# A change to a kernel

A Trainium2 kernel in raw Bass. Each change is traced through the code before it is run; then its result is given, and at the end why.

## The inputs

From the reference program:

~~~python
D_MODEL = 1024
BATCH = 1
SEQ = 256
DEPTH = 1
N_MIXERS = 2
EPS = 1e-5
CONV_WIDTH = 31
CONF_INNER = D_MODEL
SSM_EXPAND = 2
D_INNER = SSM_EXPAND * D_MODEL
SSM_HEAD_DIM = 64
SSM_HEADS = D_INNER // SSM_HEAD_DIM
SSM_GROUPS = 8
SSM_STATE = 128
SSM_CONV = 4
SSD_CHUNK = 128
SSM_CONV_DIM = D_INNER + 2 * SSM_GROUPS * SSM_STATE
SSM_IN_WIDTH = 2 * D_INNER + 2 * SSM_GROUPS * SSM_STATE + SSM_HEADS
N_EXPERTS = 32
TOP_K = 4
D_FF = D_MODEL
SWIGLU_LIMIT = 7.0
SWIGLU_ALPHA = 1.702
MOE_BLOCK = 256
kernel_name = 'hybrid_conformer_mamba2_moe_adaln'
~~~

The reference program's inputs, by name, type and shape:

~~~text
x: float32 [1, 256, 1024]
c: float32 [1, 1024]
ada_w: float32 [1, 1024, 6144]
ada_b: float32 [1, 6144]
mix_norm_g: float32 [1, 1024]
ffn_norm_g: float32 [1, 1024]
conf_pw1_w: float32 [1, 1024, 2048]
conf_pw1_b: float32 [1, 2048]
conf_dw_w: float32 [1, 31, 1024]
conf_dw_b: float32 [1, 1024]
conf_ln_g: float32 [1, 1024]
conf_ln_b: float32 [1, 1024]
conf_pw2_w: float32 [1, 1024, 1024]
conf_pw2_b: float32 [1, 1024]
ssm_in_w: float32 [0, 1024, 6176]
ssm_conv_w: float32 [0, 4, 4096]
ssm_conv_b: float32 [0, 4096]
ssm_dt_bias: float32 [0, 32]
ssm_a_log: float32 [0, 32]
ssm_d: float32 [0, 32]
ssm_norm_g: float32 [0, 2048]
ssm_out_w: float32 [0, 2048, 1024]
router_w: float32 [1, 1024, 32]
router_b: float32 [1, 32]
exp_w1: float32 [1, 32, 1024, 2048]
exp_b1: float32 [1, 32, 2048]
exp_w2: float32 [1, 32, 1024, 1024]
exp_b2: float32 [1, 32, 1024]
final_norm_g: float32 [1024]
~~~

## The kernel

This version passes the check below. Parts that the changes do not touch are left out, as marked.

~~~python
from contextlib import ExitStack
import concourse.bass as bass
from concourse import mybir
F32 = mybir.dt.float32
BF16 = mybir.dt.bfloat16
I32 = mybir.dt.int32
U32 = mybir.dt.uint32
ALU = mybir.AluOpType
ACT = mybir.ActivationFunctionType
AX = mybir.AxisListType
P = 128
EPS = 1e-5
# ... lines 13 to 19 stand in the diff
SHIFTS = 4
BLK = 32
def build_trunk(nc, x, c, ada_w, ada_b, mix_g, ffn_g, pw1_w, pw1_b, dw_w, dw_b, ln_g, ln_b,
                pw2_w, pw2_b, router_w, router_b, exp_w1, exp_b1, exp_w2, exp_b2, final_g, out):
    T, D = x.shape[1], x.shape[2]
    E = router_w.shape[2]
    F = exp_w2.shape[2]
    TAPS = dw_w.shape[1]
    PAD = TAPS - 1
    KT = D // P
    TT = T // P
    H = F // 2
    EXTRA = 8
    NCH = 12
# ... lines 34 to 40 left out
    CH_EXP = len(stream)
    assert E == 32 and T == 2 * WIDE and D == 1024 and NCH == RING and CH_EXP % RING == 0
    ctx = ExitStack()
    with ctx:
        def sb(name, shape, dt=F32):
            return ctx.enter_context(nc.sbuf_tensor(name, shape, dt))
        def sem(name):
            return ctx.enter_context(nc.semaphore(name))
# ... lines 49 to 53 left out
        NB = P // BLK
# ... lines 55 to 69 left out
        onehot = sb("onehot", [P, 2, TT, P])
# ... lines 71 to 76 left out
        xg = sb("xg", [P, 2, KT, WIDE])
# ... lines 78 to 80 left out
        actT = sb("actT", [P, 8, P])
# ... lines 82 to 93 left out
        b1s = sb("b1s", [3 * E, 2 * F], BF16)
        b1f = sb("b1f", [E, 2 * F])[:, :]
        b2f = sb("b2f", [P, H])
        g2half = sb("g2half", [P, H])
        g2full = sb("g2full", [P, D])
        rw = sb("rw", [P, KT, E])
        rb = sb("rb", [E, 1])
        ident = sb("ident", [P, P])
        mean_of = sb("mean_of", [P, P])
# ... lines 103 to 110 stand in the diff
        logit = sb("logit", [P, TT, E])
        top = sb("top", [P, TT, 8])
        topi = sb("topi", [P, TT, 8], U32)
# ... lines 114 to 119 left out
        hits, gates4 = (flat[:, at:at + TT * TOP_K * E].rearrange("p (t k e) -> p t k e", t=TT, k=TOP_K)
                        for at in (D, D + TT * TOP_K * E))
        mask = sb("mask", [P, TT, E])
        mask_bf = sb("mask_bf", [P, TT, E], BF16)
        most = sb("most", [P, 1])
# ... lines 125 to 133 stand in the diff
        fin = sb("fin", [P, TT])
# ... lines 135 to 140 stand in the diff
        S_PS = [bank[6:8], bank[4:6]]
        s_x, s_vec, s_dw, s_b1 = sem("x_in"), sem("vec_in"), sem("dw_in"), sem("b1_in")
        s_rw, s_g2b, s_fng, s_out = sem("rw_in"), sem("late_in"), sem("fng_in"), sem("out_done")
        landed = [sem(f"landed{n}") for n in range(RING)]
        used = sem("chunks_used")
        s_const, s_const_v = sem("const_ready"), sem("const_v_ready")
        p_vec, p_dw, p_x, v_vec, v_dw = sem("vec_turned"), sem("dw_turned"), sem("x_turned"), sem("vcol_ready"), sem("dwcol_ready")
        v_xa, v_xv, s_sq, p_st, s_root, s_rstd = (sem(n) for n in
            ("xT_by_act", "xT_by_dve", "squares_ready", "stat_ready", "root_ready", "rstd_ready"))
        s_cact, s_cwide, s_b1f, s_acc_free = sem("cact_ready"), sem("cwide_ready"), sem("b1_split"), sem("acc_free")
        s_row, p_row, s_mod, s_h = sem("modrow_ready"), sem("modrow_turned"), sem("mod_ready"), sem("h_ready")
        s_glu, s_u, s_sv, s_sa, s_tapw, p_taps, s_pad = (sem(n) for n in
            ("glu_ready", "u_ready", "u_shifted_by_dve", "u_shifted_by_act", "tap_weights_ready", "pe_taps_done", "pads_zeroed"))
        s_conv, s_csq, s_stat, s_m2, s_var = (sem(n) for n in
            ("conv_ready", "conv_squared", "sums_ready", "mean_squared", "variance_ready"))
        s_cent, s_silu, s_eye = sem("centred"), sem("silu_ready"), sem("eye_ready")
        s_nrm = sem("ln_normed")
        p_pw2, s_y2, s_x2, s_n2, s_h2 = sem("pw2_done"), sem("y_scaled"), sem("x2_ready"), sem("x2_normed"), sem("h2_ready")
        p_log, s_logT, p_log2, s_logit = sem("logitsT_done"), sem("logT_ready"), sem("logits_done"), sem("logit_ready")
        p_h2, s_hi, s_rest, s_mid, s_lo = sem("h2_turned"), sem("h_hi"), sem("h_rest"), sem("h_mid"), sem("h_lo")
        s_negm, s_prob, s_mask, p_pos, s_tab = sem("negmax_ready"), sem("prob_ready"), sem("mask_ready"), sem("pos_done"), sem("tables_ready")
        s_h2v, s_lov, s_gate, p_gT, s_gT, p_g2, s_b2g, p_b2, p_x2, s_x2c = (sem(n) for n in
            ("h2_ready_dve", "h_lo_dve", "gate_ready", "gate_turned", "gateT_ready", "g2_spread", "b2g_ready", "b2_done", "x2_turned", "x2_copied"))
        dve = sem("vector_steps")
        pool_s = sem("gpsimd_steps")
        sel_ready, xg_done, xg_ready, oT_done, oT_ready = (sem(n) for n in
            ("select_ready", "gathered", "xg_ready", "onehot_turned", "onehotT_ready"))
        g_clamped, sig_ready, act_ready, aT_done, aT_ready = (sem(n) for n in
# ... lines 169 to 175 stand in the diff
        def w_slot(n):
            return ring[:, n % RING, :]
        def chunk_in(n):
            return landed[n % RING], 16 * (n // RING + 1)
# ... lines 180 to 190 stand in the diff
            pw1_v = pw1_w[0].rearrange("(k p) (h n) -> p h k n", p=P, h=2)
            pw2_v = pw2_w[0].rearrange("(k p) n -> p k n", p=P)
            for n, (what, k) in enumerate(stream):
                if n >= RING:
                    sp.wait_ge(used, n - RING + 1)
                dst = w_slot(n)
                if what == "ada":
                    src = ada_w[0, (k % KT) * P:(k % KT + 1) * P, k // KT * 2048:(k // KT + 1) * 2048]
                elif what == "pw1":
                    dst = dst.rearrange("p (h k n) -> p h k n", h=2, k=KT)
                    src = pw1_v[:, :, :, k * P:(k + 1) * P]
                else:
                    dst = dst.rearrange("p (k n) -> p k n", k=KT)
                    src = pw2_v[:, :, k * 256:(k + 1) * 256]
                sp.dma_start(dst, src).then_inc(landed[n % RING], 16)
                if n == RING - 1:
                    sp.dma_start(rw[:, :, :], router_w[0].rearrange("(k p) e -> p k e", p=P)).then_inc(s_rw, 16)
                    sp.dma_start(rb[:, :], router_b[0].rearrange("(e a) -> e a", a=1)).then_inc(s_rw, 16)
                    sp.dma_start(b1f, exp_b1[0]).then_inc(s_b1, 16)
                    sp.dma_start(g2full[:, :], ada_b[0, 5 * D:6 * D].partition_broadcast(P)).then_inc(s_g2b, 16)
                    for g in range(4):
# ... lines 212 to 218 stand in the diff
                    if q < KT:
# ... lines 220 to 234 stand in the diff
            for t in range(TT):
                sp.wait_ge(s_fin, t + 1)
                sp.dma_start(out[0, t * P:(t + 1) * P, :], acc[:, t, :]).then_inc(s_out, 16)
            sp.wait_ge(s_out, 16 * TT)
        @block.gpsimd
        def _(pool):
            n = [0]
            def step(ins):
                n[0] += 1
                ins.then_inc(pool_s, 1)
            pool.memset(dwrow, 0.0).then_inc(s_pad, 1)
            step(pool.memset(ident[:, :], 0.0))
            step(pool.memset(pick[:, :, :], 0.0))
            step(pool.memset(before[:, :], 1.0))
            pool.wait_ge(pool_s, 3)
            pool.affine_select(out=ident[:, :], in_=ident[:, :], compare_op=ALU.not_equal, fill=1.0,
                               base=0, pattern=[[-1, P]], channel_multiplier=1).then_inc(s_const, 1)
            for r in range(2):
                pool.affine_select(out=pick[:, r, :], in_=pick[:, r, :], compare_op=ALU.not_equal, fill=1.0,
# ... lines 254 to 262 stand in the diff
            pool.memset(ushift, 0.0).then_inc(s_pad, 1)
            for b in (0, 2):
# ... lines 265 to 269 left out
        def _(a):
            n = [0]
            def step(ins):
                n[0] += 1
                ins.then_inc(act_s, 1)
                return n[0]
            def row(v, at, k):
                a.dma_start(vrow[at:at + k, :], v.rearrange("(r b) -> r b", b=P)).then_inc(s_vec, 16)
# ... lines 278 to 312 left out
            def modrow_out(g):
                a.wait_ge(used, number["ada", g * KT + KT - 1] + 1)
# ... lines 315 to 335 left out
            for t in range(KT):
                a.wait_ge(used, number["pw1", t] + 1)
# ... lines 338 to 356 left out
            for m in range(KT):
                a.wait_ge(p_pw2, m // 2 + 1) if m % 2 == 0 else a.wait_ge(used, number["pw2", m // 2] + 1)
# ... lines 359 to 390 left out
                a.activation(hsplit[:, 1, t, d0:d0 + 512], rest[b], ACT.Copy).then_inc(s_mid, 1)
            a.wait_ge(s_negm, 1)
# ... lines 393 to 419 stand in the diff
                                 bank[5 - h][:, 0:q * P].rearrange("p (q s) -> p q s", q=q),
# ... lines 421 to 434 stand in the diff
                    item(it, j, ws)
# ... lines 436 to 446 stand in the diff
            for t in range(TT):
                a.wait_ge(s_ssq, t + 1)
                a.activation(fin[:, t:t + 1], ssq[:, t:t + 1], ACT.Sqrt, scale=1.0 / D,
                             bias=eps[:, 0:1]).then_inc(s_fr, 1)
        @block.vector
        def _(v):
            n = [0]
            def step(ins):
                n[0] += 1
                ins.then_inc(dve, 1)
                return n[0]
            def link(ins):
                v.wait_ge(dve, step(ins))
            step(v.memset(ones_bf[:, :], 1.0))
            step(v.memset(mean_of[:, :], 1.0 / D))
            step(v.memset(slot[:, :, :], -1.0))
            step(v.memset(gate[:, :, :], 0.0))
# ... lines 464 to 475 stand in the diff
                v.wait_ge(p_x, b + 3)
                v.tensor_copy(xT[:, 4 + 2 * b:6 + 2 * b, :],
                              bank[4 + b][:, :].rearrange("p (k s) -> p k s", k=2)).then_inc(v_xv, 1)
            v.wait_ge(s_cact, 1)
            v.tensor_copy(cwide[:, :, :], cact[:, :].unsqueeze(2).to_broadcast([P, KT, 32])).then_inc(s_cwide, 1)
# ... lines 481 to 490 left out
            def modulation(g):
                v.wait_ge(p_row, g + 1)
                turned = bank[0][:, :].rearrange("p (q j r) -> p j q r", q=4, j=4)[:, :, :, 0]
                v.tensor_tensor(modcol[:, g, :].rearrange("p (j q) -> p j q", j=4), turned,
                                vcol[:, AB + 16 * g:AB + 16 * g + 16].rearrange("p (j q) -> p j q", j=4),
                                ALU.add).then_inc(s_mod, 1)
# ... lines 497 to 501 left out
            for k in range(KT):
                v.tensor_scalar(hT[:, k, :], hT[:, k, :], a1[:, k:k + 1], modcol[:, 0, k:k + 1],
                                ALU.mult, ALU.add).then_inc(s_h, 1)
# ... lines 505 to 509 left out
            def tap_weights(t):
                if t >= 2:
                    v.wait_ge(p_taps, t - 1)
                at = NB * (t % 4)
                v.tensor_tensor(taps_w[:, t % 2, :, :, :],
                                wcol[:, t // 4, :, at:at + NB].unsqueeze(3).to_broadcast([P, STEPS, NB, BLK]),
                                eye[:, :].unsqueeze(1).unsqueeze(1).to_broadcast([P, STEPS, NB, BLK]),
                                ALU.mult).then_inc(s_tapw, 1)
            def gated(t):
# ... lines 519 to 521 left out
                v.scalar_tensor_tensor(out=ubuf[:, t % 2, :], in0=bank[1 + t % 2][:, 0:T],
                                       scalar=vcol[:, PB1 + t:PB1 + t + 1], in1=glu[:, t % 2, :],
                                       op0=ALU.add, op1=ALU.mult).then_inc(s_u, 1)
# ... lines 525 to 532 left out
            def sums(t):
# ... lines 534 to 538 left out
                else:
                    v.wait_ge(s_stat, t)
                    v.tensor_tensor(stat[:, 0:T], stat[:, 0:T], conv[:, t, :], ALU.add)
                    v.tensor_tensor(stat[:, T:2 * T], stat[:, T:2 * T], csq[:, t % 2, :], ALU.add).then_inc(s_stat, 1)
# ... lines 543 to 564 left out
            for q in range(4):
                v.tensor_tensor(conv[:, 2 * q:2 * q + 2, :], conv[:, 2 * q:2 * q + 2, :],
                                over_tiles(rstd, 2), ALU.mult).then_inc(s_nrm, 1)
# ... lines 568 to 582 left out
            v.tensor_copy(b1s[0:E, :], b1f).then_inc(s_b1f, 1)
            v.wait_ge(s_b1f, 1)
            v.tensor_tensor(r1, b1f, b1s[0:E, :], ALU.subtract).then_inc(s_b1f, 1)
            v.wait_ge(s_b1f, 2)
            v.tensor_copy(b1s[E:2 * E, :], r1).then_inc(s_b1f, 1)
# ... lines 588 to 590 left out
            v.tensor_tensor(b1s[2 * E:3 * E, :], r1, mid, ALU.subtract).then_inc(s_b1f, 1)
            for m in range(KT):
                v.wait_ge(s_y2, m + 1)
                v.tensor_tensor(xT[:, m, :], xT[:, m, :], glu[:, m % 2, :], ALU.add).then_inc(s_x2, 1)
            v.wait_ge(s_x2, KT)
            rstd_out(3)
            for q in range(5):
                if q < 4:
                    v.tensor_tensor(hT[:, 2 * q:2 * q + 2, :], xT[:, 2 * q:2 * q + 2, :],
                                    over_tiles(rstd, 2), ALU.mult).then_inc(s_n2, 1)
                if q:
                    k = 2 * q - 1
                    v.wait_ge(s_n2, q)
                    v.tensor_scalar(hT[:, k, :], hT[:, k, :], a2[:, k:k + 1], modcol[:, 1, 8 + k:9 + k],
                                    ALU.mult, ALU.add).then_inc(s_h2v, 1)
# ... lines 606 to 608 left out
            v.tensor_tensor(b2g, b2f[:, :], g2half[:, :], ALU.mult).then_inc(s_b2g, 1)
            v.wait_ge(p_log, 1)
            v.wait_ge(s_rw, 32)
            v.tensor_scalar(logT[:, :], bank[6][0:E, 0:T], rb[:, 0:1], None, ALU.add).then_inc(s_logT, 1)
# ... lines 613 to 617 left out
            v.tensor_scalar(negm[:, :], top[:, :, 0], -1.0, None, ALU.mult).then_inc(s_negm, 1)
# ... lines 619 to 636 left out
                v.tensor_tensor(hsplit[:, 2, t, d0:d0 + 512], rest[b], hsplit[:, 1, t, d0:d0 + 512],
                                ALU.subtract).then_inc(s_lov, 1)
# ... lines 639 to 668 stand in the diff
            link(v.reciprocal(rp4[:, :], psum4[:, :]))
            for t in range(TT):
                step(v.tensor_scalar(gatek[:, t, :], prob[:, t, :], rp4[:, t:t + 1], None, ALU.mult))
            v.wait_ge(dve, n[0])
            for t in range(TT):
                step(v.tensor_tensor(gates4[:, t, :, :], hits[:, t, :, :],
                                     gatek[:, t, :].unsqueeze(2).to_broadcast([P, TOP_K, E]), ALU.mult))
# ... lines 676 to 683 left out
            def take_b2():
                v.wait_ge(p_b2, 1)
                v.wait_ge(s_x2c, 4)
                for t in range(TT):
                    for r in range(2):
# ... lines 689 to 705 stand in the diff
                    v.wait_ge(u_clamped, i2 + (h + 1))
                    v.wait_ge(g_clamped, i2 + (h + 1))
                    v.scalar_tensor_tensor(out=u_lim[h][:, 0:c], in0=u_lim[h][:, 0:c], scalar=1.0,
                                           in1=g_lim[h][:, 0:c], op0=ALU.add, op1=ALU.mult).then_inc(mid_act, 1)
                for h in range(2):
                    v.wait_ge(mid_act, i2 + (h + 1))
# ... lines 712 to 765 stand in the diff
                    v.tensor_copy(most[:, :], eps[:, :]).then_inc(x_sel, 1)
                    v.wait_ge(x_sel, i + 1)
# ... lines 768 to 771 left out
            for t in range(TT):
# ... lines 773 to 775 left out
                v.scalar_tensor_tensor(out=acc[:, t, :], in0=acc[:, t, :], scalar=frstd[:, t:t + 1], in1=fng,
                                       op0=ALU.mult, op1=ALU.mult).then_inc(s_fin, 1)
# ... lines 778 to 784 stand in the diff
            for k in range(KT):
                for t in range(TT):
                    ins = tr(bank[2 + k // 2][:, (k % 2) * T + t * P:(k % 2) * T + (t + 1) * P],
                             acc[:, t, k * P:(k + 1) * P], ident[:, :])
                if k % 2:
                    ins.then_inc(p_x, 1)
            def mean(b, src, k):
                return mm(bank[b][:, 0:T], mean_of[:, :], src[:, k, :], start=(k == 0), stop=(k == KT - 1))
# ... lines 793 to 798 left out
            def ada(kk):
# ... lines 800 to 807 left out
                ins.then_inc(used, 1)
# ... lines 809 to 836 left out
            for t in range(KT):
# ... lines 838 to 850 left out
                ins.then_inc(used, 1)
# ... lines 852 to 859 left out
            mm(bank[5][:, :], mean_of[:, :], stat, start=True, stop=True).then_inc(p_st, 1)
# ... lines 861 to 877 left out
            second_y.then_inc(used, 1)
            for m in range(2, KT):
# ... lines 880 to 891 left out
                ins.then_inc(used if m % 2 else p_pw2, 1)
# ... lines 893 to 918 left out
            mm(pos[:, 0:E], before[:, :], mask_bf[:, 0, :], start=True, stop=True)
            mm(pos[:, E:2 * E], ones_bf[:, :], mask_bf[:, 0, :], start=True, stop=False)
            mm(pos[:, E:2 * E], before[:, :], mask_bf[:, 1, :], start=False, stop=True)
            mm(pos[:, 2 * E:3 * E], ones_bf[:, :], mask_bf[:, 0, :], start=True, stop=False)
            mm(pos[:, 2 * E:3 * E], ones_bf[:, :], mask_bf[:, 1, :], start=False, stop=True).then_inc(p_pos, 1)
            def turn_onehot(b):
# ... lines 925 to 932 stand in the diff
                        for t in range(TT):
                            ins = mm(bank[4 + k // per][:, k % per * m:(k % per + 1) * m],
# ... lines 935 to 944 stand in the diff
                                     ysb[64 * r:64 * r + 64, 0, :], start=True, stop=True)
                    ins.then_inc(sc_done, 1)
# ... lines 947 to 973 stand in the diff
                for f in range(KT):
# ... lines 975 to 987 stand in the diff
                i, i2, b = it * UNROLL, it * (2 * UNROLL) + 2 * j, j
# ... lines 989 to 1017 stand in the diff
            ins.then_inc(p_gT, 1)
# ... lines 1019 to 1022 left out
            for r in range(2):
                for t in range(TT):
                    g = (2 * r + t) * E
# ... lines 1026 to 1031 stand in the diff
                    item(it, j, ws)
            wl = pe.value_load(wide[0:1, E:E + 1], min_val=0, max_val=1)
            pe.wait_ge(y_ready, E + 1)
# ... lines 1035 to 1058 stand in the diff
def kernel(**inputs):
    import numpy as np
# ... lines 1061 to 1072 left out
~~~

## The check

Each version is built for the chip and then run in the instruction-level simulator with its race detector on. The run must end, and the outputs must be finite and agree with the reference within bounds. A version can fail by a data race, a semaphore race, a deadlock, NaN or inf, wrong values, a read of memory that it has not written, or a refusal by the build. The simulator fills memory that was never written with NaN and refuses most reads of bytes that still belong to an earlier tile.

## Change 1, to the kernel above

~~~diff
--- before.py
+++ after.py
@@ -13,7 +13,8 @@
 LIMIT = 7.0
 ALPHA = 1.702
 TOP_K = 4
-NARROW = 64
+SMALL = 32
+MIDDLE = 64
 WIDE = 128
 RING = 12
 UNROLL = 2
@@ -103,8 +104,9 @@
         ones_bf = sb("ones_bf", [P, P], BF16)
         before = sb("before", [P, P], BF16)
         pick = sb("pick", [P, 2, P])
-        iota_n = sb("iota_n", [P, 2, NARROW])
-        iota_w = sb("iota_w", [P, 2, WIDE])
+        iota_s = sb("iota_s", [P, P // SMALL, SMALL])
+        iota_m = sb("iota_m", [P, P // MIDDLE, MIDDLE])
+        iota_w = sb("iota_w", [P, WIDE])
         iota_e = sb("iota_e", [P, E])
         eps = sb("eps", [P, 1])
         logT = sb("logT", [E, T])
@@ -125,9 +127,18 @@
         over = sb("over", [P, E])
         wide = sb("wide", [P, E + 2], I32)
         extras = sb("extras", [P, 1], I32)
-        slot = sb("slot", [P, TT, E + 1])
-        gate = sb("gate", [P, TT, E + 1])
-        bsel = sb("bsel", [3 * E, E + 1], BF16)
+        slot = sb("slot", [P, TT, E + 2])
+        gate = sb("gate", [P, TT, E + 2])
+        bsel = sb("bsel", [3 * E, E + 2], BF16)
+        extra_n = sb("extra_n", [P, 1])
+        ranked = sb("ranked", [P, E])
+        ranked_e = sb("ranked_e", [P, E], U32)
+        key = sb("key", [P, E])
+        tie = sb("tie", [P, E])
+        seq = sb("seq", [P, E + 2], I32)
+        nexte = sb("nexte", [1, E], I32)
+        xwide = sb("xwide", [1, EXTRA], I32)
+        over2 = sb("over2", [P, E])
         onehot_bf = sb("onehot_bf", [P, 2, TT, WIDE], BF16)
         bias_of = sb("bias_of", [3 * E, 2, WIDE], BF16)
         ssq = sb("ssq", [P, TT])
@@ -135,6 +146,7 @@
         frstd = sb("frstd", [P, TT])
         first = sb("first", [P, E])
         order = sb("order", [P, EXTRA])
+        orderw = sb("orderw", [P, EXTRA])
         eidx = sb("eidx", [1, EXTRA], I32)
         fng = xT[:, 0:4, :].rearrange("p k s -> p (k s)")
         bank = [ctx.enter_context(nc.psum_tensor(f"bank{n}", [P, 512], F32)) for n in range(8)]
@@ -169,7 +181,7 @@
             ("g_clamped", "sigmoid_ready", "act_ready", "act_turned", "actT_ready"))
         y_ready, sc_done, acc_done, u_clamped, mid_act = (sem(n) for n in
             ("y_ready", "scattered", "accumulated", "u_clamped", "glu_product"))
-        x_sp, x_sel = sem("extra_experts"), sem("extra_selected")
+        s_xcol, x_sel, s_seq = sem("extra_columns"), sem("extra_selected"), sem("sequence_ready")
         s_sum, s_ssq, s_fr, s_fin, s_ff = sem("sum_ready"), sem("sumsq_ready"), sem("final_root"), sem("final_scaled"), sem("final_rstd")
         block = ctx.enter_context(nc.Block())
         C0, MG, FG, PB1, DB, LG, LB, PB2, AB = 0, 8, 16, 24, 40, 48, 56, 64, 72
@@ -180,11 +192,20 @@
         def widths(eng, it):
             return [eng.value_load(wide[0:1, bass.ds(it * UNROLL + j, 1)], min_val=0, max_val=1)
                     for j in range(UNROLL + 2)]
-        def either(eng, is_wide, emit):
+        SIZES = [(MIDDLE, WIDE), (SMALL, MIDDLE)]
+        TOPS = E // 2 - 1
+        LATE = TOPS // 2
+        def either(eng, is_wide, sizes, emit):
             with eng.If(is_wide > 0):
-                emit(True)
+                emit(sizes[1])
             with eng.Else():
-                emit(False)
+                emit(sizes[0])
+        def parts(m):
+            return 2 if m == WIDE else P // m
+        def span(m):
+            return D // parts(m)
+        def up_to(m, n, r):
+            return bank[2 * r + n][:, :] if m == WIDE else bank[n][m * r:m * r + m, 0:span(m)]
         @block.sync
         def _(sp):
             sp.dma_start(acc[:, :, :], x[0].rearrange("(t p) d -> p t d", p=P)).then_inc(s_x, 16)
@@ -212,7 +233,7 @@
                         sp.dma_start(b2f[g * E:(g + 1) * E, :],
                                      exp_b2[0, :, g // 2 * H:(g // 2 + 1) * H]).then_inc(s_g2b, 16)
             w1_rows = exp_w1[0].rearrange("e (k p) n -> e k p n", p=P)
-            w2_rows = exp_w2[0].rearrange("e (q a p) n -> e q p a n", p=P, a=2)
+            w2_rows = exp_w2[0].rearrange("e (q p a) n -> e q p (a n)", p=P, a=2)
             def expert(i, e):
                 for q in range(NCH):
                     sp.wait_ge(used, i * NCH + (CH_EXP + q - RING + 1))
@@ -220,15 +241,16 @@
                         dst = w_slot(q)
                         src = w1_rows[bass.ds(e, 1), q, :, :].rearrange("e p n -> (e p) n")
                     else:
-                        dst = w_slot(q).rearrange("p (a n) -> p a n", a=2)
-                        src = w2_rows[bass.ds(e, 1), q - KT, :, :, :].rearrange("e p a n -> (e p) a n")
+                        dst = w_slot(q)
+                        src = w2_rows[bass.ds(e, 1), q - KT, :, :].rearrange("e p n -> (e p) n")
                     sp.dma_start(dst, src).then_inc(landed[q], 16)
-            with sp.Fori(0, E) as e:
-                expert(e, e)
-            sp.wait_ge(s_tab, 1)
+            expert(0, 0)
+            sp.wait_ge(s_seq, 4)
+            with sp.Fori(1, E) as i:
+                e = sp.value_load(nexte[0:1, bass.ds(i, 1)], min_val=0, max_val=E - 1)
+                expert(i, e)
             more = sp.value_load(extras[0:1, 0:1], min_val=0, max_val=EXTRA)
             with sp.If(more > 0):
-                sp.wait_ge(x_sp, 1)
                 with sp.Fori(0, more) as i:
                     e = sp.value_load(eidx[0:1, bass.ds(i, 1)], min_val=0, max_val=E - 1)
                     expert(i + E, e)
@@ -254,9 +276,11 @@
                                    base=-(64 + 32 * r), pattern=[[0, P]], channel_multiplier=1).then_inc(s_const, 1)
             pool.affine_select(out=before[:, :], in_=before[:, :], compare_op=ALU.is_gt, fill=0.0,
                                base=0, pattern=[[1, P]], channel_multiplier=-1).then_inc(s_const, 1)
-            pool.iota(iota_w[:, :, :], pattern=[[WIDE, 2], [1, WIDE]], base=0, channel_multiplier=0,
+            pool.iota(iota_w[:, :], pattern=[[1, WIDE]], base=0, channel_multiplier=0,
                       allow_small_or_imprecise_dtypes=True).then_inc(s_const, 1)
-            pool.iota(iota_n[:, :, :], pattern=[[0, 2], [1, NARROW]], base=0, channel_multiplier=0,
+            pool.iota(iota_m[:, :, :], pattern=[[0, P // MIDDLE], [1, MIDDLE]], base=0, channel_multiplier=0,
+                      allow_small_or_imprecise_dtypes=True).then_inc(s_const, 1)
+            pool.iota(iota_s[:, :, :], pattern=[[0, P // SMALL], [1, SMALL]], base=0, channel_multiplier=0,
                       allow_small_or_imprecise_dtypes=True).then_inc(s_const, 1)
             pool.iota(iota_e[:, :], pattern=[[1, E]], base=0, channel_multiplier=0,
                       allow_small_or_imprecise_dtypes=True).then_inc(s_const, 1)
@@ -393,27 +417,27 @@
             for t in range(TT):
                 a.activation(prob[:, t, :], top[:, t, 0:TOP_K], ACT.Exp, bias=negm[:, t:t + 1],
                              accum_out=psum4[:, t:t + 1]).then_inc(s_prob, 1)
-            def xg_out(cnt, b, w):
+            def xg_out(cnt, b, m):
                 a.wait_ge(xg_done, cnt)
-                if w:
+                if m == WIDE:
                     a.activation(xg[:, b, 0:4, :], bank[4][:, :].rearrange("p (k s) -> p k s", k=4), ACT.Copy)
                     a.activation(xg[:, b, 4:8, :], bank[5][:, :].rearrange("p (k s) -> p k s", k=4),
                                  ACT.Copy).then_inc(xg_ready, 1)
                 else:
-                    a.activation(xg[:, b, :, 0:NARROW], bank[4][:, :].rearrange("p (k s) -> p k s", k=KT),
+                    a.activation(xg[:, b, :, 0:m], bank[4][:, 0:KT * m].rearrange("p (k s) -> p k s", k=KT),
                                  ACT.Copy).then_inc(xg_ready, 1)
             def oT_out(cnt, b):
                 a.wait_ge(oT_done, cnt)
                 a.activation(onehotT[:, b, :, :], bank[6][:, 0:TT * P].rearrange("p (t s) -> p t s", t=TT),
                              ACT.Copy).then_inc(oT_ready, 1)
-            def sigmoids(i2, w):
-                c = H if w else H // 2
+            def sigmoids(i2, m):
+                c = 4 * m
                 for h in range(2):
                     a.wait_ge(g_clamped, i2 + (h + 1))
                     a.activation(act[:, h * c:(h + 1) * c], g_lim[h][:, 0:c], ACT.Sigmoid,
                                  scale=ALPHA).then_inc(sig_ready, 1)
-            def actT_out(i2, w):
-                q = 4 if w else 2
+            def actT_out(i2, m):
+                q = KT * m // WIDE // 2
                 for h in range(2):
                     a.wait_ge(aT_done, i2 + (h + 1))
                     a.activation(actT[:, q * h:q * h + q, :],
@@ -421,14 +445,15 @@
                                  ACT.Copy).then_inc(aT_ready, 1)
             def item(it, j, ws):
                 i, i2 = it * UNROLL, it * (2 * UNROLL) + 2 * j
-                either(a, ws[j + 1], lambda w: sigmoids(i2, w))
-                either(a, ws[j + 2], lambda w: xg_out(i + (j + 2), 1 - j, w))
+                either(a, ws[j + 1], SIZES[j], lambda m: sigmoids(i2, m))
+                either(a, ws[j + 2], SIZES[1 - j], lambda m: xg_out(i + (j + 2), 1 - j, m))
                 oT_out(i + (j + 2), 1 - j)
-                either(a, ws[j + 1], lambda w: actT_out(i2, w))
+                either(a, ws[j + 1], SIZES[j], lambda m: actT_out(i2, m))
             a.wait_ge(s_tab, 1)
             w0 = a.value_load(wide[0:1, 1:2], min_val=0, max_val=1)
             oT_out(1, 0)
-            either(a, w0, lambda w: xg_out(1, 0, w))
+            either(a, w0, SIZES[0], lambda m: xg_out(1, 0, m))
+            a.wait_ge(s_seq, 4)
             with a.Fori(0, E // UNROLL) as it:
                 ws = widths(a, it)
                 for j in range(UNROLL):
@@ -436,11 +461,12 @@
             more = a.value_load(extras[0:1, 0:1], min_val=0, max_val=EXTRA)
             with a.If(more > 0):
                 with a.Fori(0, more) as i:
+                    xw = a.value_load(xwide[0:1, bass.ds(i, 1)], min_val=0, max_val=1)
                     with a.If(i > 0):
                         oT_out(i + (E + 1), 0)
-                        xg_out(i + (E + 1), 0, True)
-                    sigmoids(i * 2 + 2 * E, True)
-                    actT_out(i * 2 + 2 * E, True)
+                        either(a, xw, SIZES[0], lambda m: xg_out(i + (E + 1), 0, m))
+                    either(a, xw, SIZES[0], lambda m: sigmoids(i * 2 + 2 * E, m))
+                    either(a, xw, SIZES[0], lambda m: actT_out(i * 2 + 2 * E, m))
             for t in range(TT):
                 a.wait_ge(s_sum, 1)
                 a.activation(ring[:, t, 0:D], acc[:, t, :], ACT.Square, accum_out=ssq[:, t:t + 1]).then_inc(s_ssq, 1)
@@ -464,12 +490,18 @@
             step(v.memset(bsel[:, :], 0.0))
             v.memset(ysb[:, :, :], 0.0).then_inc(y_ready, 1)
             step(v.memset(wide[:, :], 0))
+            step(v.memset(seq[:, 0:1], 0))
+            step(v.memset(seq[:, 1:2], 1))
+            step(v.memset(seq[:, E + 1:E + 2], E + 1))
             v.memset(eps[:, :], EPS).then_inc(s_const_v, 1)
             v.wait_ge(dve, n[0])
             v.wait_ge(s_const_v, 1)
-            v.wait_ge(s_const, 7)
+            v.wait_ge(s_const, 8)
             for b in range(3):
-                step(v.tensor_copy(bsel[E * b:E * b + E, 0:E], ident[0:E, 0:E]))
+                step(v.tensor_copy(bsel[E * b:E * b + E, 1:E + 1], ident[0:E, 0:E]))
+            step(v.tensor_scalar(tie[:, :], iota_e[:, :], -1.0, float(E - 1), ALU.mult, ALU.add))
+            v.wait_ge(dve, n[0])
+            step(v.memset(tie[:, 0:1], -float(E * E * E)))
             v.tensor_reduce(eye[:, :], ident[:, :].rearrange("p (j c) -> p c j", j=SHIFTS), AX.X, ALU.add
                             ).then_inc(s_eye, 1)
             for b in range(2):
@@ -639,30 +671,30 @@
             rest_of(0)
             rest_of(1)
             v.wait_ge(p_pos, 1)
-            link(v.scalar_tensor_tensor(out=slot[:, :, 0:E], in0=bank[0][:, 0:TT * E].rearrange("p (t e) -> p t e", t=TT),
+            link(v.scalar_tensor_tensor(out=slot[:, :, 1:E + 1], in0=bank[0][:, 0:TT * E].rearrange("p (t e) -> p t e", t=TT),
                                         scalar=1.0, in1=mask[:, :, :], op0=ALU.add, op1=ALU.mult))
-            link(v.tensor_scalar(slot[:, :, 0:E], slot[:, :, 0:E], -1.0, None, ALU.add))
+            link(v.tensor_scalar(slot[:, :, 1:E + 1], slot[:, :, 1:E + 1], -1.0, None, ALU.add))
             counts = bank[0][:, TT * E:TT * E + E]
-            step(v.tensor_scalar(wide[:, 1:E + 1], counts, float(NARROW), None, ALU.is_gt))
-            link(v.tensor_scalar(over[:, :], counts, float(WIDE), None, ALU.is_gt))
-            link(v.tensor_reduce(most[:, :], over[:, :], AX.X, ALU.add))
-            step(v.tensor_scalar(wide[:, E + 1:E + 2], most[:, :], 0.0, None, ALU.is_gt))
-            v.tensor_copy(extras[:, :], most[:, :]).then_inc(s_tab, 1)
+            v.tensor_scalar(wide[:, 1:2], counts[:, 0:1], float(MIDDLE), None, ALU.is_gt).then_inc(s_tab, 1)
+            step(v.scalar_tensor_tensor(out=key[:, :], in0=counts, scalar=float(E), in1=tie[:, :],
+                                        op0=ALU.mult, op1=ALU.add))
+            step(v.tensor_scalar(over[:, :], counts, float(WIDE), None, ALU.is_gt))
+            step(v.tensor_scalar(over2[:, :], counts, float(WIDE + MIDDLE), None, ALU.is_gt))
             rest_of(2)
             rest_of(3)
             v.wait_ge(s_tab, 1)
-            def select(i, b, w, second=0):
-                iota = iota_w[:, second, :] if w else iota_n[:, :, :].rearrange("p a s -> p (a s)")
-                m = WIDE if w else NARROW
+            def select(e, b, m):
+                iota = {SMALL: iota_s[:, :, :].rearrange("p a s -> p (a s)"), WIDE: iota_w[:, :],
+                        MIDDLE: iota_m[:, :, :].rearrange("p a s -> p (a s)")}[m]
                 for t in range(TT):
-                    v.tensor_scalar(onehot[:, b, t, :], iota, slot[:, t, bass.ds(i, 1)], None,
+                    v.tensor_scalar(onehot[:, b, t, :], iota, slot[:, t, bass.ds(e, 1)], None,
                                     ALU.is_equal).then_inc(sel_ready, 1)
-                    v.tensor_scalar(onehot_bf[:, b, t, 0:m], iota[:, 0:m], slot[:, t, bass.ds(i, 1)], None,
+                    v.tensor_scalar(onehot_bf[:, b, t, 0:m], iota[:, 0:m], slot[:, t, bass.ds(e, 1)], None,
                                     ALU.is_equal).then_inc(sel_ready, 1)
-                v.tensor_copy(bias_of[:, b, 0:m], bsel[:, bass.ds(i, 1)].to_broadcast([3 * E, m])
+                v.tensor_copy(bias_of[:, b, 0:m], bsel[:, bass.ds(e, 1)].to_broadcast([3 * E, m])
                               ).then_inc(sel_ready, 1)
             w0 = v.value_load(wide[0:1, 1:2], min_val=0, max_val=1)
-            either(v, w0, lambda w: select(0, 0, w))
+            either(v, w0, SIZES[0], lambda m: select(1, 0, m))
             low(1)
             low(3)
             v.wait_ge(s_prob, TT)
@@ -689,17 +721,18 @@
                         ins = v.tensor_tensor(acc[:, t, r * H:(r + 1) * H], acc[:, t, r * H:(r + 1) * H],
                                               S_PS[t][r][:, :], ALU.add)
                 ins.then_inc(acc_done, 1)
-            def accumulate(i2, i, t):
+            def accumulate(i2, at, t):
                 v.wait_ge(sc_done, i2 + t + 1)
                 for r in range(2):
                     ins = v.scalar_tensor_tensor(out=acc[:, t, r * H:(r + 1) * H], in0=S_PS[t][r][:, :],
-                                                 scalar=gate[:, t, bass.ds(i, 1)],
+                                                 scalar=gate[:, t, bass.ds(at, 1)],
                                                  in1=acc[:, t, r * H:(r + 1) * H], op0=ALU.mult, op1=ALU.add)
                 ins.then_inc(acc_done, 1)
-            def activations(i2, w):
-                c = H if w else H // 2
+            def activations(i2, m):
+                c = 4 * m
                 for h in range(2):
-                    g_ps, u_ps = (bank[2 * h + n][:, :] if w else bank[n][:, h * c:(h + 1) * c] for n in range(2))
+                    g_ps, u_ps = (bank[2 * h + n][:, :] if m == WIDE else bank[n][:, h * c:(h + 1) * c] if m == MIDDLE
+                                  else bank[n][:, bass.ds(h, c, 2)] for n in range(2))
                     v.tensor_scalar(g_lim[h][:, 0:c], g_ps, LIMIT, None, ALU.min).then_inc(g_clamped, 1)
                     v.tensor_scalar(u_lim[h][:, 0:c], u_ps, LIMIT, -LIMIT, ALU.min, ALU.max).then_inc(u_clamped, 1)
                 for h in range(2):
@@ -712,54 +745,92 @@
                     v.wait_ge(sig_ready, i2 + (h + 1))
                     v.tensor_tensor(act[:, h * c:(h + 1) * c], act[:, h * c:(h + 1) * c], u_lim[h][:, 0:c],
                                     ALU.mult).then_inc(act_ready, 1)
-            def y_out(w):
-                if w:
+            def y_out(m):
+                if m == WIDE:
                     v.tensor_tensor(ysb[:, 0, :], bank[2][:, :], g2full[:, 0:H], ALU.mult)
                     v.tensor_tensor(ysb[:, 1, :], bank[3][:, :], g2full[:, H:], ALU.mult).then_inc(y_ready, 1)
                 else:
                     v.tensor_tensor(ysb[:, 0, :], bank[2][:, :], g2half[:, :], ALU.mult).then_inc(y_ready, 1)
-            def item(it, j, ws):
-                i, i2 = it * UNROLL, it * (2 * UNROLL) + 2 * j
+            def item(it, j, ws, es):
+                i2 = it * (2 * UNROLL) + 2 * j
                 ch = it * (UNROLL * NCH) + (CH_EXP + NCH * j)
-                def select_next(w):
+                def select_next(m):
                     v.wait_ge(used, ch - 4)
-                    select(i + (j + 1), 1 - j, w)
-                either(v, ws[j + 2], select_next)
+                    select(es[j + 2], 1 - j, m)
+                either(v, ws[j + 2], SIZES[1 - j], select_next)
                 for t in range(TT):
-                    accumulate(i2, i + j, t)
-                def middle(w):
+                    accumulate(i2, es[j], t)
+                def middle(m):
                     v.wait_ge(used, ch + KT)
-                    activations(i2, w)
+                    activations(i2, m)
                     v.wait_ge(used, ch + NCH)
-                    y_out(w)
-                either(v, ws[j + 1], middle)
+                    y_out(m)
+                either(v, ws[j + 1], SIZES[j], middle)
+            v.wait_ge(dve, n[0])
+            for r in range(E // 8):
+                at = slice(8 * r, 8 * r + 8)
+                link(v.max(ranked[:, at], key[:, :]))
+                link(v.max_index(ranked_e[:, at], ranked[:, at], key[:, :]))
+                if r < E // 8 - 1:
+                    link(v.match_replace(key[:, :], ranked[:, at], key[:, :], -float(E * E * E * E)))
+            late, early, rest_e = slice(0, LATE), slice(LATE, TOPS), slice(TOPS, E - 1)
+            for where, ranks, most_rows in ((slice(3, E + 1, 4), early, MIDDLE), (slice(5, E + 1, 4), late, MIDDLE),
+                                            (slice(2, E + 1, 2), rest_e, SMALL)):
+                step(v.tensor_scalar(wide[:, where], ranked[:, ranks], E * (most_rows + 1) - 0.5, None, ALU.is_gt))
+                step(v.tensor_scalar(seq[:, where], ranked_e[:, ranks], 1.0, None, ALU.add))
+                step(v.tensor_copy(nexte[0:1, slice(where.start - 1, E, where.step)], ranked_e[0:1, ranks]))
+            link(v.tensor_reduce(most[:, :], over2[:, :], AX.X, ALU.add))
+            v.tensor_scalar(wide[:, E + 1:E + 2], most[:, :], 0.0, None, ALU.is_gt).then_inc(s_seq, 1)
+            link(v.tensor_reduce(extra_n[:, :], over[:, :], AX.X, ALU.add))
+            v.tensor_copy(extras[:, :], extra_n[:, :]).then_inc(s_seq, 1)
             link(v.tensor_scalar(first[:, :], iota_e[:, :], -1.0, float(E), ALU.mult, ALU.add))
+            link(v.scalar_tensor_tensor(out=first[:, :], in0=over2[:, :], scalar=2.0 * E, in1=first[:, :],
+                                        op0=ALU.mult, op1=ALU.add))
             link(v.tensor_tensor(first[:, :], first[:, :], over[:, :], ALU.mult))
             link(v.max(order[:, :], first[:, :]))
-            v.tensor_scalar(eidx[:, :], order[0:1, :], -1.0, float(E), ALU.mult, ALU.add).then_inc(x_sp, 1)
-            v.wait_ge(x_sp, 1)
+            link(v.tensor_scalar(orderw[:, :], order[:, :], 2.0 * E, None, ALU.is_gt))
+            v.tensor_copy(xwide[:, :], orderw[0:1, :]).then_inc(s_seq, 1)
+            link(v.scalar_tensor_tensor(out=order[:, :], in0=orderw[:, :], scalar=-2.0 * E, in1=order[:, :],
+                                        op0=ALU.mult, op1=ALU.add))
+            v.tensor_scalar(eidx[:, :], order[0:1, :], -1.0, float(E), ALU.mult, ALU.add).then_inc(s_seq, 1)
+            v.wait_ge(s_seq, 4)
+            def prepare_extra(e):
+                step(v.tensor_scalar(slot[:, :, E + 1:E + 2], slot[:, :, bass.ds(e + 1, 1)], float(-WIDE), None, ALU.add))
+                v.tensor_copy(bsel[:, E + 1:E + 2], bsel[:, bass.ds(e + 1, 1)]).then_inc(s_xcol, 1)
             e0 = v.value_load(eidx[0:1, 0:1], min_val=0, max_val=E)
-            step(v.tensor_scalar(slot[:, :, E:E + 1], slot[:, :, bass.ds(e0, 1)], float(-WIDE), None, ALU.add))
-            step(v.tensor_copy(bsel[:, E:E + 1], bsel[:, bass.ds(e0, 1)]))
+            prepare_extra(e0)
+            v.wait_ge(s_xcol, 1)
             take_b2()
             v.wait_ge(dve, n[0])
             v.wait_ge(acc_done, 1)
             with v.Fori(0, E // UNROLL) as it:
                 ws = widths(v, it)
+                es = [v.value_load(seq[0:1, bass.ds(it * UNROLL + j, 1)], min_val=0, max_val=E + 1)
+                      for j in range(UNROLL + 2)]
                 for j in range(UNROLL):
-                    item(it, j, ws)
-            for t in range(TT):
-                accumulate(2 * E, E, t)
+                    item(it, j, ws, es)
+            last_e = v.value_load(seq[0:1, E:E + 1], min_val=0, max_val=E + 1)
+            for t in range(TT):
+                accumulate(2 * E, last_e, t)
             more = v.value_load(extras[0:1, 0:1], min_val=0, max_val=EXTRA)
             with v.If(more > 0):
                 with v.Fori(0, more) as i:
                     e = v.value_load(eidx[0:1, bass.ds(i, 1)], min_val=0, max_val=E - 1)
+                    xw = v.value_load(xwide[0:1, bass.ds(i, 1)], min_val=0, max_val=1)
+                    def chosen(m):
+                        v.wait_ge(s_xcol, i + 1)
+                        select(E + 1, 0, m)
+                    def up_done(m):
+                        v.wait_ge(used, i * NCH + (CH_EXP + E * NCH + KT))
+                        activations(i * 2 + 2 * E, m)
+                    def down_done(m):
+                        v.wait_ge(used, i * NCH + (CH_EXP + E * NCH + NCH))
+                        y_out(m)
                     with v.If(i > 0):
-                        select(e, 0, True, second=1)
-                    v.wait_ge(used, i * NCH + (CH_EXP + E * NCH + KT))
-                    activations(i * 2 + 2 * E, True)
-                    v.wait_ge(used, i * NCH + (CH_EXP + E * NCH + NCH))
-                    y_out(True)
+                        prepare_extra(e)
+                        either(v, xw, SIZES[0], chosen)
+                    either(v, xw, SIZES[0], up_done)
+                    either(v, xw, SIZES[0], down_done)
                     for t in range(TT):
                         accumulate(i * 2 + (2 * E + 2), e + 1, t)
                     v.wait_ge(acc_done, i * 2 + (2 * E + 5))
@@ -778,7 +849,7 @@
         @block.tensor
         def _(pe):
             mm, tr = pe.matmul, pe.transpose
-            pe.wait_ge(s_const, 7)
+            pe.wait_ge(s_const, 8)
             pe.wait_ge(s_vec, 16 * 9)
             tr(bank[0][:, 0:120], vrow[0:120, :], ident[0:120, 0:120]).then_inc(p_vec, 1)
             pe.wait_ge(s_x, 16)
@@ -925,8 +996,7 @@
                 for t in range(TT):
                     ins = tr(bank[6][:, t * P:(t + 1) * P], onehot[:, b, t, :], ident[:, :])
                 ins.then_inc(oT_done, 1)
-            def gather(b, w):
-                m = WIDE if w else NARROW
+            def gather(b, m):
                 per = 512 // m
                 for k in range(KT):
                     for part in range(3):
@@ -935,10 +1005,10 @@
                                      hsplit[:, part, t, k * P:(k + 1) * P], onehot_bf[:, b, t, 0:m],
                                      start=(part == 0 and t == 0), stop=(part == 2 and t == TT - 1))
                 ins.then_inc(xg_done, 1)
-            def scatter(b, w):
+            def scatter(b, m):
                 for t in range(TT):
                     for r in range(2):
-                        if w:
+                        if m == WIDE:
                             ins = mm(S_PS[t][r][:, :], onehotT[:, b, t, :], ysb[:, r, :], start=True, stop=True)
                         else:
                             ins = mm(S_PS[t][r][:, :], onehotT[64 * r:64 * r + 64, b, t, :],
@@ -947,27 +1017,26 @@
             def arrived(i, q):
                 pe.wait_ge(landed[q], i * 16 + 16 * (CH_EXP // RING + 1))
                 return w_slot(q)
-            def up_bias(b, w):
+            def up_bias(b, m):
                 for n in range(2):
-                    for h in range(2):
-                        m, dst = (WIDE, bank[2 * h + n][:, :]) if w else (NARROW, bank[n][64 * h:64 * h + 64, :])
-                        mm(dst, bias_of[:, b, 0:m], b1s[:, n * F + h * H:n * F + (h + 1) * H],
-                           start=True, stop=False)
-            def up(i, b, w, ks):
+                    for r in range(parts(m)):
+                        at = n * F + r * span(m)
+                        mm(up_to(m, n, r), bias_of[:, b, 0:m], b1s[:, at:at + span(m)], start=True, stop=False)
+            def up(i, b, m, ks):
                 for k in ks:
                     wk = arrived(i, k)
                     for n in range(2):
-                        for h in range(2):
-                            m, dst = (WIDE, bank[2 * h + n][:, :]) if w else (NARROW, bank[n][64 * h:64 * h + 64, :])
-                            ins = mm(dst, xg[:, b, k, 0:m], wk[:, n * F + h * H:n * F + (h + 1) * H],
+                        for r in range(parts(m)):
+                            at = n * F + r * span(m)
+                            ins = mm(up_to(m, n, r), xg[:, b, k, 0:m], wk[:, at:at + span(m)],
                                      start=False, stop=(k == KT - 1))
                     ins.then_inc(used, 1)
-            def down(i, i2, w):
-                q = 4 if w else 2
+            def down(i, i2, m):
+                q = KT * m // WIDE // 2
                 for h in range(2):
                     pe.wait_ge(act_ready, i2 + (h + 1))
                     for n in range(q):
-                        ins = tr(bank[5 - h][:, n * P:(n + 1) * P], act[:, (h * q + n) * P:(h * q + n + 1) * P],
+                        ins = tr(bank[5 - h][:, n * P:(n + 1) * P], act[:, bass.ds((h * q + n - n % 2) * P + n % 2, P, 2) if q > 1 else slice(h * P, h * P + P)],
                                  ident[:, :])
                     ins.then_inc(aT_done, 1)
                 pe.wait_ge(aT_ready, i2 + 1)
@@ -975,13 +1044,13 @@
                     if f == q:
                         pe.wait_ge(aT_ready, i2 + 2)
                     wk = arrived(i, KT + f // 2) if f % 2 == 0 else wk
+                    at = f // (2 * q) * m
+                    sides = 2 if m == SMALL else 1
+                    row = m * (f % sides)
                     for r in range(2):
-                        if w:
-                            dst, lhsT = bank[2 + r][:, :], actT[:, f, :]
-                        else:
-                            dst, lhsT = bank[2][64 * r:64 * r + 64, :], actT[:, f % 4, 64 * (f // 4):64 * (f // 4) + 64]
-                        ins = mm(dst, lhsT, wk[:, f % 2 * D + r * H:f % 2 * D + (r + 1) * H],
-                                 start=(f == 0), stop=(f == KT - 1))
+                        dst = bank[2 + r][:, :] if m == WIDE else bank[2][64 * r + row:64 * r + row + m, :]
+                        ins = mm(dst, actT[:, f % (2 * q), at:at + m], wk[:, f % 2 * D + r * H:f % 2 * D + (r + 1) * H],
+                                 start=(f < sides), stop=(f >= KT - sides))
                     if f % 2:
                         ins.then_inc(used, 1)
             def item(it, j, ws):
@@ -989,29 +1058,29 @@
                 i = i + j
                 pe.wait_ge(xg_ready, i + 1)
                 pe.wait_ge(oT_ready, i + 1)
-                def first(w):
-                    if w:
+                def first(m):
+                    if m == WIDE:
                         pe.wait_ge(y_ready, i + 1)
-                    up_bias(b, w)
-                    up(i, b, w, range(2))
-                either(pe, ws[j + 1], first)
+                    up_bias(b, m)
+                    up(i, b, m, range(2))
+                either(pe, ws[j + 1], SIZES[j], first)
                 pe.wait_ge(y_ready, i + 1)
                 pe.wait_ge(acc_done, i2 + 1)
-                either(pe, ws[j], lambda w: scatter(1 - b, w))
-                either(pe, ws[j + 1], lambda w: up(i, b, w, range(2, KT)))
+                either(pe, ws[j], SIZES[1 - j], lambda m: scatter(1 - b, m))
+                either(pe, ws[j + 1], SIZES[j], lambda m: up(i, b, m, range(2, KT)))
                 pe.wait_ge(sel_ready, i * 5 + 10)
                 pe.wait_ge(acc_done, i2 + 3)
-                either(pe, ws[j + 2], lambda w: gather(1 - b, w))
+                either(pe, ws[j + 2], SIZES[1 - j], lambda m: gather(1 - b, m))
                 turn_onehot(1 - b)
                 pe.wait_ge(xg_ready, i + 2)
-                either(pe, ws[j + 1], lambda w: down(i, i2, w))
+                either(pe, ws[j + 1], SIZES[j], lambda m: down(i, i2, m))
             pe.wait_ge(s_tab, 1)
             w0 = pe.value_load(wide[0:1, 1:2], min_val=0, max_val=1)
             pe.wait_ge(sel_ready, 5)
             turn_onehot(0)
             pe.wait_ge(s_lo, 2)
             pe.wait_ge(s_lov, 2)
-            either(pe, w0, lambda w: gather(0, w))
+            either(pe, w0, SIZES[0], lambda m: gather(0, m))
             pe.wait_ge(s_gate, TT)
             for t in range(TT):
                 ins = tr(bank[7][:, t * P:(t + 1) * P], gate4[:, t, :, :].rearrange("p r e -> p (r e)"), ident[:, :])
@@ -1026,6 +1095,7 @@
                     ins = mm(S_PS[t][r][:, :], gateT4[g:g + E, t * P:(t + 1) * P], b2g[g:g + E, :],
                              start=True, stop=True)
             ins.then_inc(p_b2, 1)
+            pe.wait_ge(s_seq, 4)
             with pe.Fori(0, E // UNROLL) as it:
                 ws = widths(pe, it)
                 for j in range(UNROLL):
@@ -1035,24 +1105,27 @@
             pe.wait_ge(oT_ready, E + 1)
             pe.wait_ge(xg_ready, E + 1)
             pe.wait_ge(acc_done, 2 * E + 1)
-            either(pe, wl, lambda w: scatter(1, w))
+            either(pe, wl, SIZES[1], lambda m: scatter(1, m))
             more = pe.value_load(extras[0:1, 0:1], min_val=0, max_val=EXTRA)
             with pe.If(more > 0):
                 with pe.Fori(0, more) as i:
+                    xw = pe.value_load(xwide[0:1, bass.ds(i, 1)], min_val=0, max_val=1)
                     with pe.If(i > 0):
                         pe.wait_ge(sel_ready, i * 5 + 5 * (E + 1))
                         pe.wait_ge(acc_done, i * 2 + (2 * E + 3))
                         turn_onehot(0)
-                        gather(0, True)
+                        either(pe, xw, SIZES[0], lambda m: gather(0, m))
                     pe.wait_ge(xg_ready, i + (E + 1))
                     pe.wait_ge(y_ready, i + (E + 1))
-                    up_bias(0, True)
-                    up(i + E, 0, True, range(KT))
+                    def all_up(m):
+                        up_bias(0, m)
+                        up(i + E, 0, m, range(KT))
+                    either(pe, xw, SIZES[0], all_up)
                     pe.wait_ge(acc_done, i * 2 + (2 * E + 3))
-                    down(i + E, i * 2 + 2 * E, True)
+                    either(pe, xw, SIZES[0], lambda m: down(i + E, i * 2 + 2 * E, m))
                     pe.wait_ge(y_ready, i + (E + 2))
                     pe.wait_ge(oT_ready, i + (E + 1))
-                    scatter(0, True)
+                    either(pe, xw, SIZES[0], lambda m: scatter(0, m))
 _INS = ["x", "c", "ada_w", "ada_b", "mix_norm_g", "ffn_norm_g", "conf_pw1_w", "conf_pw1_b", "conf_dw_w",
         "conf_dw_b", "conf_ln_g", "conf_ln_b", "conf_pw2_w", "conf_pw2_b", "router_w", "router_b",
         "exp_w1", "exp_b1", "exp_w2", "exp_b2", "final_norm_g"]
~~~

### Trace

1. Hunks in order.
 - Constants: NARROW becomes SMALL=32 and MIDDLE=64.
 - Buffers: iota_s is new, iota_m takes the place of iota_n, and iota_w is reshaped. `slot`, `gate` and `bsel` grow to E+2=34 columns. extra_n, ranked, ranked_e, key, tie, seq, nexte, xwide, over2 and orderw are new.
 - Semaphores: x_sp goes; s_xcol and s_seq come.
 - Helpers: SIZES, TOPS=15, LATE=7, `parts`, `span`, `up_to`.
 - sync: the w2 view is now `(q p a)`; expert 0 is issued early, the rest through `nexte`.
 - gpsimd: four iotas.
 - scalar: sizes instead of flags.
 - vector: columns shift by one, experts are ranked, `es` registers are added, and the extras get a width.
 - tensor: `up`, `down`, `gather` and `scatter` by size; an s_seq wait.

2. Constants. s_const increments are ident 1, pick 2, before 1 and iotas 4, total 8; both waits say 8. The old count was 7 with three iotas, consistent. iota_s repeats 0..31 four times, iota_m 0..63 twice. All three iotas still flatten to 128 columns. The SBUF change is under 2 KiB per partition, and the total cannot be formed.

3. Ranking. `key = counts*32 + tie`, with tie 31-e, and -32768 for expert 0. With counts at most 256, expert 0 always ranks last and the other keys are distinct. Four rounds of max/max_index, with match_replace in the first three, are each linked. The slices are `slice(3,33,4)` = 3..31, 8 entries against ranks 7..14; `slice(5,33,4)` = 5..29, 7 against ranks 0..6; `slice(2,33,2)` = 2..32, 16 against ranks 15..30. Together they fill positions 2..32. The `nexte` starts 2, 4 and 1 up to 32 give 8, 7 and 16 entries, so nexte[p-1]=seq[p]-1. nexte[0] is never written, but `Fori(1, E)` never reads it.

4. Can an even position, which holds at most MIDDLE, receive more than 64 rows? There are 256*4=1024 assignments, and the sixteenth largest is at most 1024/16=64. The threshold 32*65-0.5=2079.5 separates 64*32+31=2079 from 65*32=2080. SMALL uses 1055.5 in the same way. No rows are lost.

5. Column shift. slot and bsel now use e+1. Did gate already use e+1? The old item i accumulated expert i-1 with column i, and the final call used column E, so gate was already shifted. seq[0]=0 selects the zero gate column at the first item, and `last_e = seq[E]` serves the last. The gate-filling lines are left out.

6. SMALL up. Outputs are bank[n][32r:32r+32, 0:256] for r=0..3. Each group opens with a bias matmul in its own quadrant; the Trainium skill's PSUM page says a `first_mm` clears only the quadrants written, so the four groups do not disturb each other. The tensor page allows start partitions 0/32/64/96. `bank[n][:, bass.ds(h, c, 2)]` with c=128 reads columns 0,2..254, then 1,3..255, all written.

7. SMALL down. act column h*128+j on partition group r holds feature 256r+2j+h. Transposed with q=1, actT[p, h, 32r+s] is feature 256r+2p+h. Chunk f takes slot f%2 at 32*(f//2), against w2 row 256*(f//2)+2p+f%2 under the new view: they match. Even and odd f go to rows 64r and 64r+32; start for f<2, stop for f>=6. Is the sum of the two halves lost? `scatter` contracts 64 rows of onehotT, where iota_s repeats every 32, so both halves are added. All 128 rows of bank[2] that `y_out` reads are written.

8. MIDDLE and WIDE down. For MIDDLE (q=2), the transpose takes `(2h)*128 + n` step 2, giving features 512r+256h+2p+n; f=4r+2h+n uses w2 row 256(2r+h)+2p+n: equal. For WIDE the last start is 769, and the last element is 769+254=1023, inside the 1024 columns that two halves of c=512 fill.

9. Gather. SMALL has per=16, so all k land in bank[4][:, 0:256], exactly what `xg_out` reads. Each k finishes before the next start, and clearing bits leaves data.

10. Parity. Item j uses SIZES[j] for ws[j+1], SIZES[1-j] for ws[j] and ws[j+2], on every engine. First trip: wide[0]=0 gives a SMALL scatter of the zeroed ysb, the same 64-row reads as the old narrow path. The initialisation of onehotT is in left-out lines. Last trip: ws[3] is wide[33] with SIZES[0], matching the extra's first gather.

11. Is bank[0] overwritten while `counts` is still read? s_tab now fires before key, over and over2 read it. The tensor engine meanwhile uses banks 4 to 7 in the printed lines, and first writes bank 0 in the loop after `pe.wait_ge(s_seq, 4)`. Those increments follow `v.wait_ge(dve, n[0])`, which covers the three reads.

12. s_seq increments four times: wide[E+1], extras, xwide, eidx. The stepped writes of wide, seq and nexte come before a link that waits on the full dve count. sync, scalar, tensor and vector wait for 4 before the loop's loads. Early loads touch only wide column 1, written before s_tab.

13. Could s_seq deadlock? It precedes `take_b2`. tensor reaches p_b2 before its own s_seq wait; scalar finishes `xg_out(1, 0)` first. sync issues expert 0 and then waits, and no printed step of the vector engine before s_seq needs expert 1. The chain is acyclic.

14. Extras. At most seven experts exceed 128, so EXTRA=8 suffices. order is 64+32-e for counts above 192 and 32-e otherwise; order>64 separates them, and subtracting 64 leaves 32-e, from which eidx recovers e. With none, eidx=32 and column 33 is read and written within bounds. xwide[0] agrees with wide[33], since larger ones sort first. `prepare_extra` raises s_xcol to 1, then i+1 for i>0; `chosen` waits i+1 before `select(E + 1, 0, m)`. The earlier slot write carries dve only. Could it be late? The following bsel copy is on the same strict-FIFO engine, and its completion is awaited.

15. Operands. key takes one PSUM input; other pairs start on partition 0. sel_ready stays five per select, so 10+5i and 165+5i hold.

16. Forecast: the riskiest access is the reuse of bank 0 after the earlier s_tab, closed by `pe.wait_ge(s_seq, 4)`; next is the split down-sum, closed by the 64-row scatter. No failing line was found. Remaining risk lies in builder limits on registers, nested branches and strided slices. The version is expected to pass.

Verdict before the run: it passes the check (chance of passing: 80 in 100).

### Result

The version passed the check. It also gave the right result on a Trainium2 chip.

## Why change 1 passed

A near version failed with a data race:

~~~text
RaceCondition: Single-core race (core 0)
READ(act) without proper synchronization with prior op WRITE(act) which is DVE instruction #298, but this READ is only synchronized with DVE instructions through #297.
Prior Instruction I-1828 : DVE TensorTensor wait:S[sigmoid_ready]>=R[DVE_tmp_1769] out=[dt.float32@act_set+128:[[1024, 128], [1, 128]]] in=[dt.float32@act_set+128:[[1024, 128], [1, 128]], dt.float32@scratch_set+1536:[[2048, 128], [1, 128]]] op=AluOpType.mult  update:S[act_ready]++1
[cut]
~~~

From that version to this one:

~~~diff
--- before.py
+++ after.py
@@ -732,5 +732,6 @@
                 c = 4 * m
                 for h in range(2):
-                    g_ps, u_ps = (bank[2 * h + n][:, :] if m == WIDE else bank[n][:, h * c:(h + 1) * c] for n in range(2))
+                    g_ps, u_ps = (bank[2 * h + n][:, :] if m == WIDE else bank[n][:, h * c:(h + 1) * c] if m == MIDDLE
+                                  else bank[n][:, bass.ds(h, c, 2)] for n in range(2))
                     v.tensor_scalar(g_lim[h][:, 0:c], g_ps, LIMIT, None, ALU.min).then_inc(g_clamped, 1)
                     v.tensor_scalar(u_lim[h][:, 0:c], u_ps, LIMIT, -LIMIT, ALU.min, ALU.max).then_inc(u_clamped, 1)
@@ -1036,5 +1037,5 @@
                     pe.wait_ge(act_ready, i2 + (h + 1))
                     for n in range(q):
-                        ins = tr(bank[5 - h][:, n * P:(n + 1) * P], act[:, bass.ds((h * q + n - n % 2) * P + n % 2, P, 2)],
+                        ins = tr(bank[5 - h][:, n * P:(n + 1) * P], act[:, bass.ds((h * q + n - n % 2) * P + n % 2, P, 2) if q > 1 else slice(h * P, h * P + P)],
                                  ident[:, :])
                     ins.then_inc(aT_done, 1)
~~~

The easiest place to break is the SMALL case (m=32) of `down`, where c=128 and q=1. The vector engine writes act in halves, `act[:, h * c:(h + 1) * c]`, each raising act_ready; the tensor engine waits `act_ready, i2 + (h + 1)` and then transposes.

In the near version the transpose always read `bass.ds((h * q + n - n % 2) * P + n % 2, P, 2)`. With q=1, n=0, h=0 that is columns 0, 2..254, so it reads half of columns 128..255 while only the first half's product has been awaited. The message shows this: the read is synchronized through #297, while #298 writes `act_set+128`, columns 128..255, the h=1 half. The reading instruction is cut from the message; the h=0 transpose is the likely one.

In this version `slice(h * P, h * P + P)` for q=1 reads exactly the half that was awaited. The even/odd split of features moves to the PSUM read `bank[n][:, bass.ds(h, c, 2)]`, so w2's `(q p a)` rows still match. For q=2 and q=4 the strided pairs stay inside one half: h=0 ends at column 255 of c=256, and at 511 of c=512.

The deciding rule, from the code and the message: a read of bytes that another engine writes may touch only what the waits its engine has passed cover.

The trace in hindsight. The forecast was right. Steps 6 and 7 traced the deciding SMALL layout: strided PSUM read, contiguous act half, features 256r+2p+h. They proved the values but never set each transpose's columns against the act_ready count it waits for, which is the line the near version broke. Step 8 gave the WIDE bound 769+254=1023, correct, but likewise not the per-half bound at h=0.

Step 4's bound of 64 and the thresholds 2079.5 and 1055.5 recount correctly. Steps 5 and 10 leaned on left-out lines for gate and onehotT. The result settles the register and nesting doubts of step 16; the chip run gave the right result too. Step 16 named bank 0 as riskiest rather than act.

To carry over. When a strided read is added to a buffer filled in halves under a counting semaphore, list for every tile size the columns each read touches and compare them with the half its wait covers, the smallest size included.
